# A change to a kernel

A Trainium2 kernel in raw Bass. Each change is traced through the code before it is run; then its result is given, and at the end why.

## The inputs

From the reference program:

~~~python
D_MODEL = 1024
BATCH = 1
SEQ = 1024
DEPTH = 1
DEC_BATCH = 8
DEC_SEQ = 1
PAST_LEN = 8192
PAGE_SIZE = 128
D_POOL = D_MODEL // 2
D_MLSTM = D_MODEL - D_POOL
POOL_WINDOWS = (2, 4, 8, 16)
POOL_GROUPS = len(POOL_WINDOWS)
POOL_GC = D_POOL // POOL_GROUPS
POOL_BUF = max(POOL_WINDOWS) - 1
NH = 4
DH = D_MLSTM // NH
MLSTM_CHUNK = 64
D_FF = 4 * D_MODEL
IN_DIM = D_POOL + 4 * D_MLSTM + 2 * NH
ALPHA = (2.0 * DEPTH) ** 0.25
BETA = (8.0 * DEPTH) ** -0.25
LN_EPS = 1e-5
kernel_name = "hymba_pool_mlstm_deepnorm_step"
_drawn_inputs = setup_inputs
def setup_inputs(seed: int = 0) -> dict:
    key = jax.random.key(seed)
    ks = jax.random.split(key, 24)
    nrm = jax.random.normal
    f32 = jnp.float32
    x_prompt = nrm(ks[0], (BATCH, SEQ, D_MODEL), f32)
    x_sample = nrm(ks[1], (DEC_BATCH, DEC_SEQ, D_MODEL), f32)
    state_pool = nrm(ks[2], (DEPTH, DEC_BATCH, POOL_BUF, D_POOL), f32)
    state_C = 0.5 * nrm(ks[3], (DEPTH, DEC_BATCH, NH, DH, DH), f32)
    state_n = 0.5 * nrm(ks[4], (DEPTH, DEC_BATCH, NH, DH), f32)
    state_m = nrm(ks[5], (DEPTH, DEC_BATCH, NH), f32)
    w_in = nrm(ks[6], (DEPTH, D_MODEL, IN_DIM), f32) * D_MODEL ** -0.5
    i_bias = 0.1 * nrm(ks[7], (DEPTH, NH), f32)
    f_bias = jnp.broadcast_to(jnp.linspace(3.0, 6.0, NH, dtype=f32), (DEPTH, NH)) + 0.1 * nrm(ks[8], (DEPTH, NH), f32)
    b_gate = jnp.concatenate([i_bias, f_bias], axis=-1)
    w_pool = nrm(ks[9], (DEPTH, POOL_GROUPS, POOL_GC, POOL_GC), f32) * POOL_GC ** -0.5
    pool_scale = 1.0 + 0.02 * nrm(ks[10], (DEPTH, D_POOL), f32)
    w_out = nrm(ks[11], (DEPTH, D_MODEL, D_MODEL), f32) * (D_MODEL ** -0.5) * BETA
    ln1_g = 1.0 + 0.02 * nrm(ks[12], (DEPTH, D_MODEL), f32)
    ln1_b = 0.02 * nrm(ks[13], (DEPTH, D_MODEL), f32)
    w_ff1 = nrm(ks[14], (DEPTH, D_MODEL, D_FF), f32) * D_MODEL ** -0.5
    b_ff1 = 0.02 * nrm(ks[15], (DEPTH, D_FF), f32)
    w_ff2 = nrm(ks[16], (DEPTH, D_FF, D_MODEL), f32) * (D_FF ** -0.5) * BETA
    b_ff2 = 0.02 * nrm(ks[17], (DEPTH, D_MODEL), f32)
    ln2_g = 1.0 + 0.02 * nrm(ks[18], (DEPTH, D_MODEL), f32)
    ln2_b = 0.02 * nrm(ks[19], (DEPTH, D_MODEL), f32)
    return {"x_prompt": x_prompt, "x_sample": x_sample,
            "state_pool": state_pool, "state_C": state_C, "state_n": state_n, "state_m": state_m,
            "w_in": w_in, "b_gate": b_gate, "w_pool": w_pool, "pool_scale": pool_scale,
            "w_out": w_out, "ln1_g": ln1_g, "ln1_b": ln1_b, "w_ff1": w_ff1, "b_ff1": b_ff1,
            "w_ff2": w_ff2, "b_ff2": b_ff2, "ln2_g": ln2_g, "ln2_b": ln2_b}
def setup_inputs(seed=0):
    import zlib
    import numpy as np
    out = dict(_drawn_inputs(seed))
    spreads = {}
    factors = {'pool_scale': 21.752,
     'ln1_g': 2.777,
     'b_ff1': 4.704,
     'b_ff2': 18.593,
     'ln2_g': 8.333,
     'ln2_b': 8.223,
     'ln1_b': 6.832}
    for name, (base, spread) in spreads.items():
        noise = np.random.default_rng([zlib.crc32(name.encode()), seed]).standard_normal(out[name].shape)
        drawn = base * np.exp(spread * noise) if base else spread * noise
        out[name] = jnp.asarray(drawn.astype(out[name].dtype))
    for name, factor in factors.items():
        out[name] = (out[name] * factor).astype(out[name].dtype)
    return out
~~~

## The kernel

This version passes the check below. Parts that the changes do not touch are left out, as marked.

~~~python
from contextlib import ExitStack
import concourse.bass as bass
from concourse import mybir
F32, F32R = mybir.dt.float32, mybir.dt.float32r
ACT = mybir.ActivationFunctionType
ALU = mybir.AluOpType
AX = mybir.AxisListType
P = 128
SEQ, NS = 1024, 8
D = 1024
KC = D // P
NT = SEQ + NS
# ... lines 13 to 18 left out
DFF = 4 * D
FG = 512
NG = DFF // FG
HALF = NT // 2
HB = HALF // 2
NCL = 2
NSU = DFF // 256 - NCL
NOP = 7
GROUPS = ((0, 4), (4, 4), (8, 3), (11, 3))
UW = 256
# ... lines 29 to 45 left out
def build_layer(nc, a):
    ctx = ExitStack()
    with ctx:
# ... lines 49 to 56 left out
        XROW = NT * 4
# ... lines 58 to 63 left out
        XH = at("x_hi", [P, KC, NT], o_xh, F32R)
        XL = at("x_lo", [P, KC, NT], o_xl, F32R)
        Y = at("y_acc", [P, KC, NT], o_r1)
        RAW = at("w_raw", [P, 2, KC * UW], o_raw)
        WH = at("w_hi", [P, 2, KC * UW], o_wh, F32R)
        WL = at("w_lo", [P, 2, KC * UW], o_wl, F32R)
# ... lines 70 to 75 left out
        SLOT = 22528
        o_fa = o_raw + 2 * SLOT
        SR = [at(f"s_raw{q}", [P, KC, UW], o_raw + SLOT * q) for q in range(2)]
        SRL = [at(f"s_raw_lo{q}", [P, KC, UW], o_raw + SLOT * q, F32R) for q in range(2)]
        SS = [at(f"s_sum{q}", [P, 3, 4 * P], o_raw + SLOT * q + 8192) for q in range(2)]
        SSL = [at(f"s_sum_lo{q}", [P, 3, 4 * P], o_raw + SLOT * q + 8192, F32R) for q in range(2)]
        SH = [at(f"s_hi{q}", [P, 4, 4 * P], o_raw + SLOT * q + 14336, F32R) for q in range(2)]
# ... lines 83 to 89 left out
        DR = [at(f"d_raw{x}", [P, 4, 512], o_raw + 8192 * x) for x in range(9)]
# ... lines 91 to 130 left out
        CST = put("const_T", [P, 92])
        SMALL = put("small", [P, 64])
# ... lines 133 to 138 left out
        RL = at("w_raw_lo", [P, 2, KC * UW], o_raw, F32R)
# ... lines 140 to 155 left out
        HT = at("h_unit", [P, 2, NT], o_fa)
        TMP = at("up_tmp", [P, 2, HALF], o_fa + 2 * XROW)
# ... lines 158 to 166 left out
        TL = [at(f"t{x + 2}_lo", [P, 4, HALF], o_top[x] + TOP, F32R) for x in range(3)]
        TH = [at(f"t{x + 2}_hi", [P, 4, HALF], o_top[x], F32R) for x in range(3)]
        assert o_xn + 2 * TOP <= o_end and o_raw + 9 * 8192 <= o_end
        TPH = at("tq_hi", [P, 3, 2, HB], o_r1, F32R)
        TPR = at("tq_sum", [P, 3, 2, HB], o_r1 + 6208)
        TPL = at("tq_lo", [P, 3, 2, HB], o_r1 + 6208, F32R)
        IWR = at("iw_raw", [P, 4, UW], o_r1 + 12416)
        IWRL = at("iw_raw_lo", [P, 4, UW], o_r1 + 12416, F32R)
        IWH = at("iw_hi", [P, NOP, UW], o_r1 + 4 * XROW, F32R)
        IWS = at("iw_sum", [P, 3, UW], o_r1 + 6 * XROW)
# ... lines 177 to 182 stand in the diff
        NN = at("n_nat", [P, P], R["u_nat"])
        two = [ctx.enter_context(nc.psum_tensor(f"bank{i}", [P, 2, 512], F32)) for i in range(4)]
        bank = [two[i // 2][:, i % 2, :] for i in range(8)]
        PA, PC, PD = [two[2], two[0]], two[3], two[1]
        B_, S_, T_, D_, N_ = bank[3:8]
        IN_A, IN_B = bank[6][:, 0:HB], bank[7][:, 0:HB]
# ... lines 189 to 212 left out
        sn_out, qk_in, vs_in, qC_ready = sem("sn_out"), sem("qk_in"), sem("vs_in"), sem("qC_ready")
# ... lines 214 to 223 left out
        squared, var_ready, ln_rstd = stT_read, stT_ready, colT_read
        SQ0, VAR0, RSTD0 = 2, 2, 3
        xv_ready, x1_hi, x1_lo = sem("xv_ready"), sem("x1_hi"), sem("x1_lo")
        in_done, in_copied, in_added = kvT_ready, v_ready, kw_ready
        iw_sum, iw_hi, iw_lo = P_ready, E_ready, qi_ready
# ... lines 229 to 235 stand in the diff
        up_done, up_copied, up_added = sem("up_done"), sem("up_copied"), sem("up_added")
        relu_even, relu_22, sq_even, sq_22, sq_21, t_out = (
            sem("relu_even"), sem("relu_22"), sem("sq_even"), sem("sq_22"), sem("sq_21"), sem("t_out"))
        hc_out = [sem("hc_out0"), sem("hc_out1")]
        op_out = [sem(f"op_out{x}") for x in range(NOP)]
# ... lines 241 to 244 left out
        dn_done, z_copied, dn_added, combined = sem("dn_done"), sem("z_copied"), sem("dn_added"), sem("combined")
# ... lines 246 to 258 left out
        def halves(ap):
            return ap.rearrange("p (i n) -> p i n", i=2)
        def pair_sum(pp):
            return pp[:, :, 0:HB]
        B11, T4, B21, T1, T2, T3, B22 = range(NOP)
# ... lines 264 to 299 left out
        def at_unit(j, r):
            return lambda k, c: j * (2 * k) + (k * r + c)
# ... lines 302 to 307 left out
        y_d = nc.dram_tensor("x1_d", (P, KC, NT), F32, kind="Internal").ap()
        def at_pair(j, ahead=0):
            return lambda base, k, c: j * k + (base + k * (ahead - 1) + c)
# ... lines 311 to 357 left out
        G1, B1, B2, PS, BF = 0, 8, 16, 24, 28
# ... lines 359 to 411 left out
        def _(sp):
# ... lines 413 to 491 left out
            for i in range(NCL):
                s = U_FFN + i
                sp.wait_ge(lo_done, s - 1)
                sp.dma_start(wslot(RAW, s), w1_v[:, :, UW * i:UW * (i + 1)]).then_inc(raw_in[s % 2], 16)
            def load_unit(j, r):
# ... lines 497 to 512 stand in the diff
                store(j, r, T1, HT[:, 0:1, HALF:NT])
                sp.wait_ge(t_out, n(4, 3))
                store(j, r, T2, TMP[:, 1:2, :])
            def store_last(j, r):
                n = at_unit(j, r)
                sp.wait_ge(sq_21, n(1, 1))
                store(j, r, B21, HT[:, 1:2, 0:HALF])
                sp.wait_ge(t_out, n(4, 4))
                store(j, r, T4, TU[:, 1:2, :])
            def load_w(g, x, dst):
                p0, n = GROUPS[g]
                cols = slice(512 * (x in (A21, A22)), 512 * (x in (A21, A22)) + 512)
                sp.dma_start(dst, w2q_v[:, p0:p0 + n, x in (A12, A22), cols]).then_inc(dw_in[x], 16)
            def load_h(t):
                g, i, n = op_of(t)
                p0 = GROUPS[g][0]
                sp.wait_ge(op_out[i], 16 * (p0 + n))
                sp.dma_start(h_slot(t, XLS), ops_v[i, :, p0:p0 + n, :]).then_inc(dh_in[t % 3], 16)
            sp.wait_ge(lo_done, U_FFN + 2)
            load_unit(0, 0)
            for b in range(NBLK):
                sp.wait_ge(sq_c, 4 * (b + 1))
# ... lines 535 to 553 stand in the diff
            load_w(0, A21, a21_raw(0))
            load_w(0, A22, DR[1][:, :, :])
# ... lines 556 to 562 stand in the diff
            for x in range(NOP):
                sp.wait_ge(op_out[x], 16 * NSU)
            for t in range(1, NOP * len(GROUPS)):
                g, i, _ = op_of(t)
                more = g + 1 < len(GROUPS)
                sp.wait_ge(dn_done, 4 * t)
                if 3 <= t + 2 < NOP * len(GROUPS):
# ... lines 570 to 601 left out
        def _(pool):
# ... lines 603 to 711 left out
            def load_iw(j, ahead=0):
                for r in range(2):
                    pool.dma_start(IWR[:, 2 * r:2 * r + 2, :].rearrange("p q (k n) -> p (q k) n", k=2),
                                   w1_v[:, 4:8, bass.ds(j * (2 * UW) + UW * (NCL + 2 * ahead + r), P)]).then_inc(iw_in, 16)
            pool.wait_ge(xv_ready, KC * NBLK)
            for i in range(4):
                pool.dma_start(y_d[:, 2 * i:2 * i + 2, :], Y[:, 2 * i:2 * i + 2, :]).then_inc(y_out, 16)
            pool.wait_ge(y_out, DMA0 + 64)
            pool.wait_ge(t_sum, 5)
            load_iw(1)
            b11, b12, b21, b22 = (Y[:, 4 + 2 * (x // 2):6 + 2 * (x // 2), HB * (x % 2):HB * (x % 2 + 1)] for x in range(4))
            G.tensor_tensor(T1S[:, :, :], b12, b11, ALU.subtract).then_inc(iw_sum, 1)
            pool.wait_ge(iw_sum, IS0 + 1)
            G.tensor_tensor(TPR[:, 0, :, :], b22, T1S[:, :, :], ALU.subtract).then_inc(iw_sum, 1)
            G.tensor_tensor(TPR[:, 1, :, :], b22, b12, ALU.subtract).then_inc(iw_sum, 1)
            pool.wait_ge(iw_sum, IS0 + 2)
            G.tensor_tensor(TPR[:, 2, :, :], b21, TPR[:, 0, :, :], ALU.subtract).then_inc(iw_sum, 1)
            pool.wait_ge(iw_hi, IH0 + 1)
            G.tensor_tensor(TPL[:, :, :, :], TPR[:, :, :, :], TPH[:, :, :, :].bitcast(F32), ALU.subtract).then_inc(iw_lo, 1)
            pool.wait_ge(iw_hi, IH0 + 2)
# ... lines 732 to 744 stand in the diff
            pool.wait_ge(gb_in, 32)
            for t, (t0, n) in enumerate(L2T[:8]):
                if t < N_NORMED:
                    pool.wait_ge(l2_norm, 2 * t + 2)
# ... lines 749 to 757 left out
        def _(act):
# ... lines 759 to 1053 left out
            def s_hi_12(n, r, quarters=2):
                act.wait_ge(s_in[r], n(8, 16) if r == 0 else n(8, 8))
                if quarters == 1:
                    A(SH[r][:, 0, :].rearrange("p (k n) -> p k n", n=P), SR[r][:, 0:4, 0:P], ACT.Copy).then_inc(s_hi, 1)
                    return
                A(SH[r][:, 0:2, :].rearrange("p i (k n) -> p (i k) n", n=P), SR[r][:, :, 0:P], ACT.Copy).then_inc(s_hi, 1)
            def s_hi_34(n, r):
                act.wait_ge(s_sum, n(4, 2))
                A(SH[r][:, 2:4, :], SS[r][:, 0:2, :], ACT.Copy).then_inc(s_hi, 1)
            def up_unit(j, r, first=False):
# ... lines 1064 to 1098 left out
                A(HT[:, 0, :], HT[:, 0, :], ACT.Square).then_inc(sq_even, 1)
                if r:
                    iw_hi_sums(1)
                else:
                    act.wait_ge(iw_sum, IS0 + 4)
                    A(TPH[:, :, :, :], TPR[:, :, :, :], ACT.Copy).then_inc(iw_hi, 1)
                hidden_21(n, r)
            def hidden_21(n, r):
                act.wait_ge(up_done, n(7, 7))
                act.wait_ge(op_out[B21], n(16, 0))
                A(halves(HT[:, 1, 0:HALF]), pair_sum(PA[r]), ACT.Relu, bias=SMALL[:, 5 + 2 * r:6 + 2 * r]).then_inc(up_copied, 1)
                act.wait_ge(up_copied, n(4, 4))
                A(HT[:, 1, 0:HALF], HT[:, 1, 0:HALF], ACT.Square).then_inc(sq_21, 1)
            def iw_hi_raw(j, ahead=0):
                act.wait_ge(iw_sum, at_pair(j, ahead)(IS0 + 4, 4, 3))
                A(IWH[:, 0:4, :], IWR[:, :, :], ACT.Copy).then_inc(iw_hi, 1)
# ... lines 1115 to 1129 stand in the diff
                A(HT[:, 1, HALF:NT], HT[:, 1, HALF:NT], ACT.Square).then_inc(sq_22, 1)
            def hidden_even(n, r):
# ... lines 1132 to 1188 stand in the diff
            def w_hi_part(t):
                g, i, n = op_of(t)
                if i in (0, 1, 2):
                    act.wait_ge(dw_in[(A11, A22, A12)[i]], 16 * (g + 1))
                else:
                    act.wait_ge(d_sum, 4 * g + (2, 3, 2, 4)[i - 3])
                if t == 0:
                    act.wait_ge(up_done, 7 * (NSU - 1) + 4)
                elif t < 3:
                    act.wait_ge(up_done, 7 * (NSU - 1) + 6)
                else:
                    act.wait_ge(dn_done, 4 * (t - 2))
                A(w_hi_slot(t), DR[w_home(t)][:, 0:n, :], ACT.Copy).then_inc(dw_hi, 1)
            def h_hi_part(t):
                act.wait_ge(dh_in[t % 3], 16 * (t // 3 + 1))
                if t == 1:
                    act.wait_ge(d_sum, 2)
                A(h_slot(t, XH), h_slot(t, XLS), ACT.Copy).then_inc(dh_hi, 1)
# ... lines 1207 to 1306 left out
        def _(dve):
# ... lines 1308 to 1834 left out
            def s_lo_12(n, r, quarters=2):
                dve.wait_ge(s_hi, n(5, 1))
                dve.wait_ge(s_sum, n(4, 4))
                if quarters == 1:
                    V.tensor_tensor(SRL[r][:, 0:4, 0:P], SR[r][:, 0:4, 0:P],
                                    SH[r][:, 0, :].bitcast(F32).rearrange("p (k n) -> p k n", n=P), ALU.subtract).then_inc(s_lo, 1)
                    return
                V.tensor_tensor(SRL[r][:, :, 0:P], SR[r][:, :, 0:P],
                                SH[r][:, 0:2, :].bitcast(F32).rearrange("p i (k n) -> p (i k) n", n=P), ALU.subtract).then_inc(s_lo, 1)
            def s_lo_34(n, r):
                dve.wait_ge(s_hi, n(5, 2))
                V.tensor_tensor(SSL[r][:, 0:2, :], SS[r][:, 0:2, :], SH[r][:, 2:4, :].bitcast(F32), ALU.subtract).then_inc(s_lo, 1)
            def s_lo_5(n, r):
                dve.wait_ge(s_hi, n(5, 3))
                V.tensor_tensor(SRL[r][:, 0:4, P:2 * P], SR[r][:, 0:4, P:2 * P],
                                SH[r][:, 0, :].bitcast(F32).rearrange("p (k n) -> p k n", n=P), ALU.subtract).then_inc(s_lo, 1)
            def s_lo_6(n, r):
                dve.wait_ge(s_hi, n(5, 4))
                V.tensor_tensor(SSL[r][:, 2, :], SS[r][:, 2, :], SH[r][:, 1, :].bitcast(F32), ALU.subtract).then_inc(s_lo, 1)
            def s_lo_7(n, r):
# ... lines 1855 to 1882 stand in the diff
                dve.wait_ge(up_done, n(7, 2))
                dve.wait_ge(up_copied, n(4, 1))
                dve.wait_ge(op_out[B11], n(16, 0))
                dve.wait_ge(t_out, n(4, 0))
                V.tensor_tensor(halves(HT[:, 0, 0:HALF]), halves(TMP[:, 0, :]), pair_sum(PC), ALU.add).then_inc(up_added, 1)
                s_lo_6(n, r)
# ... lines 1889 to 1891 left out
                if r:
                    iw_sums(1)
                dve.wait_ge(up_done, n(7, 5))
                dve.wait_ge(up_copied, n(4, 3))
                dve.wait_ge(op_out[B22], n(16, 0))
                V.tensor_tensor(halves(HT[:, 1, HALF:NT]), halves(TMP[:, 0, :]), pair_sum(PA[r]), ALU.add).then_inc(up_added, 1)
                s_lo_34(m, 1 - r)
                dve.wait_ge(up_done, n(7, 6))
                dve.wait_ge(up_copied, n(4, 2))
# ... lines 1901 to 1908 stand in the diff
                dve.wait_ge(sq_even, n(1, 1))
                dve.wait_ge(op_out[T3], n(16, 0))
                if first:
                    dve.wait_ge(hc_out[0], 32)
                V.tensor_tensor(TU[:, 0, :], h22, h12, ALU.subtract).then_inc(t_out, 1)
                dve.wait_ge(t_out, n(4, 1))
                V.tensor_tensor(h12, h12, h11, ALU.subtract).then_inc(t_out, 1)
                dve.wait_ge(up_added, n(3, 3))
                dve.wait_ge(t_out, n(4, 2))
                V.tensor_tensor(TMP[:, 1, :], h22, h12, ALU.subtract).then_inc(t_out, 1)
                dve.wait_ge(t_out, n(4, 3))
# ... lines 1920 to 1988 stand in the diff
                    d_sums(0, 2)
                    d_sums(0, 1)
                hidden_sums(n)
            def d_sums(g, x):
                n = GROUPS[g][1]
                a11, a22, a12, a21 = DR[0][:, 0:n, :], DR[1][:, 0:n, :], DR[5][:, 0:n, :], a21_raw(g)
                s1, s2, s4, s3 = DR[3][:, 0:n, :], DR[7][:, 0:n, :], DR[8][:, 0:n, :], DR[a21_home(g)][:, 0:n, :]
                free = {1: 4, 3: 5, 4: 7}.get(x)
                if free and g:
                    dve.wait_ge(dn_done, 4 * (NOP * (g - 1) + free))
                if x == 1:
                    dve.wait_ge(dw_in[A21], 16 * (g + 1))
                    dve.wait_ge(dw_in[A22], 16 * (g + 1))
                    if g == 0:
                        dve.wait_ge(up_done, 7 * NSU)
                    V.tensor_tensor(s1, a21, a22, ALU.add).then_inc(d_sum, 1)
# ... lines 2005 to 2035 left out
            def d_add(t, m):
# ... lines 2037 to 2039 left out
                dve.wait_ge(dn_done, 4 * t + m + 1)
                if i in Z_OF:
                    y = halves(Z[:, Z_OF[i], m, :])
                    if g == 1:
                        dve.wait_ge(z_copied, copy_no[i, m])
                    else:
# ... lines 2046 to 2051 stand in the diff
                    stt(y, y, ALPHA, pair_sum(PM[m]), ALU.mult, ALU.add).then_inc(dn_added, 1)
                else:
                    V.tensor_tensor(y, y, pair_sum(PM[m]), ALU.add).then_inc(dn_added, 1)
            def combine_first():
                dve.wait_ge(dn_added, add_no[NOP * 3 + 2, 3])
                y11 = quad(0)
                V.tensor_tensor(y11, y11, Z[:, 0, :, :], ALU.add).then_inc(combined, 1)
            def combine_t1():
                dve.wait_ge(dn_added, add_no[NOP * 3 + 3, 3])
# ... lines 2061 to 2063 left out
            def combine_t2():
                dve.wait_ge(dn_added, add_no[NOP * 3 + 4, 3])
# ... lines 2066 to 2150 left out
            s_lo_12(at_unit(0, 0), 0)
# ... lines 2152 to 2155 left out
            s_lo_34(at_unit(0, 0), 0)
# ... lines 2157 to 2163 left out
            with dve.Fori(1, NSU // 2 - 1) as j:
                up_first(j)
                up_second(j)
            up_first(NSU // 2 - 1)
# ... lines 2168 to 2174 stand in the diff
            h_lo_part(2)
            d_add(1, 2)
            d_sums(0, 3)
            d_add(1, 3)
# ... lines 2179 to 2181 left out
            for t in range(2, NOP * len(GROUPS)):
                g, i, _ = op_of(t)
                more = t + 2 < NOP * len(GROUPS)
# ... lines 2185 to 2241 left out
        def _(pe):
# ... lines 2243 to 2350 left out
            def seven(u):
# ... lines 2352 to 2354 left out
                sum_lo = lambda x: lambda k: place(WL, u, x)[:, P * k:P * (k + 1)]
                raw_lo = lambda x: lambda k: wslot(RL, u)[:, 4 * (x % 2) + k, P * (x // 2):P * (x // 2 + 1)]
                x_of = lambda half, b: (lambda k: XH[:, 4 * half + k, blk(b)], lambda k: XL[:, 4 * half + k, blk(b)])
                t_of = lambda x: (lambda k: t_at(x, False, k), lambda k: t_at(x, True, k))
                def product(b, w_hi, w_lo, xs, start, stop):
                    for k in range(4):
                        o = bank[b][:, 0:BLK]
                        mm(o, w_hi(k), xs[0](k), start and k == 0, False)
                        mm(o, w_hi(k), xs[1](k), False, False)
                        last = mm(o, w_lo(k), xs[0](k), False, stop and k == 3)
                    return last
# ... lines 2366 to 2523 left out
            def product(out, w_hi, w_lo, x_hi_, x_lo_, start, stop, n_done=1, first_half=None, second_half=None):
                for i in range(2):
                    if i and first_half is not None:
                        last.then_inc(first_half, 1)
                    if i and second_half is not None:
                        pe.wait_ge(*second_half)
                    o, ns = out[:, i, 0:HB], slice(HB * i, HB * (i + 1))
                    for k in range(4):
                        mm(o, w_hi(k), x_hi_[:, k, ns], start and k == 0, False)
                        mm(o, w_hi(k), x_lo_[:, k, ns], False, False)
                        last = mm(o, w_lo(k), x_hi_[:, k, ns], False, stop and k == 3)
                last.then_inc(up_done, n_done)
            X11, X12, X21, X22 = ((XH[:, 4 * (x // 2):4 * (x // 2) + 4, HALF * (x % 2):HALF * (x % 2 + 1)],
                                   XL[:, 4 * (x // 2):4 * (x // 2) + 4, HALF * (x % 2):HALF * (x % 2 + 1)]) for x in range(4))
            XT2, XT3, XT4 = ((TH[x][:, :, :], TL[x][:, :, :]) for x in range(3))
            def up_unit(j, r, first=False):
                n = at_unit(j, r)
                hi = lambda x: lambda k: SH[r][:, x, P * k:P * (k + 1)]
                sum_lo = lambda x: lambda k: SSL[r][:, x, P * k:P * (k + 1)]
                raw_lo = lambda x: lambda k: SRL[r][:, 4 * (x % 2) + k, P * (x // 2):P * (x // 2 + 1)]
# ... lines 2544 to 2572 left out
            def unit_parts(r):
                hi = lambda x: lambda k: SH[r][:, x, P * k:P * (k + 1)]
                sum_lo = lambda x: lambda k: SSL[r][:, x, P * k:P * (k + 1)]
                raw_lo = lambda x: lambda k: SRL[r][:, 4 * (x % 2) + k, P * (x // 2):P * (x // 2 + 1)]
                return hi, sum_lo, raw_lo
            Q11, QT1, Q21, Q22 = ((XH[:, 4 + 2 * (x // 2):6 + 2 * (x // 2), HB * (x % 2):HB * (x % 2 + 1)],
                                   XL[:, 4 + 2 * (x // 2):6 + 2 * (x // 2), HB * (x % 2):HB * (x % 2 + 1)]) for x in range(4))
            QT2, QT3, QT4 = ((TPH[:, x, :, :], TPL[:, x, :, :]) for x in range(3))
            W11, W12, WS3, W22 = ((IWH[:, x, :], IWRL[:, x, :]) for x in range(4))
            WS1, WS2, WS4 = ((IWH[:, 4 + x, :], IWSL[:, x, :]) for x in range(3))
            def inner(out, w, x, start, stop):
                for k in range(2):
                    cs = slice(P * k, P * (k + 1))
                    mm(out, w[0][:, cs], x[0][:, k, :], start and k == 0, False)
                    mm(out, w[0][:, cs], x[1][:, k, :], False, False)
                    last = mm(out, w[1][:, cs], x[0][:, k, :], False, stop and k == 1)
                last.then_inc(in_done, 1)
            def up_first(j):
                n, q = at_unit(j, 0), at_pair(j)
                hi, sum_lo, raw_lo = unit_parts(0)
# ... lines 2593 to 2603 stand in the diff
                pe.wait_ge(in_added, q(AD0, N_AD, 1))
# ... lines 2605 to 2627 stand in the diff
                pe.wait_ge(s_lo, n(5, 1))
                pe.wait_ge(up_copied, n(4, -4))
                product(PA[1], hi(0), raw_lo(0), *X11, True, False, n_done=2)
                pe.wait_ge(s_lo, n(5, 2))
                pe.wait_ge(up_added, n(3, 0))
                product(PD, hi(3), sum_lo(1), *X12, True, False)
                pe.wait_ge(up_copied, n(4, 1))
                product(PA[1], hi(2), sum_lo(0), *XT2, False, False)
                pe.wait_ge(s_lo, n(5, 4))
                pe.wait_ge(up_copied, n(4, 2))
                product(PD, hi(1), sum_lo(2), *X22, False, True)
# ... lines 2639 to 2646 stand in the diff
                pe.wait_ge(dw_lo, t + 1)
                pe.wait_ge(dh_lo, t + 1)
                for m in range(4):
                    cs = slice(P * m, P * (m + 1))
                    if t == 0:
                        if m == 1:
                            pe.wait_ge(up_added, 3 * NSU)
                        elif m == 3:
                            pe.wait_ge(up_copied, 4 * NSU)
# ... lines 2656 to 2659 left out
                    for x in range(2):
                        o, ns = PM[m][:, x, 0:HB], slice(HB * x, HB * (x + 1))
# ... lines 2662 to 2753 left out
~~~

## The check

Each version is built for the chip and then run in the instruction-level simulator with its race detector on. The run must end, and the outputs must be finite and agree with the reference within bounds. A version can fail by a data race, a semaphore race, a deadlock, NaN or inf, wrong values, a read of memory that it has not written, or a refusal by the build. The simulator fills memory that was never written with NaN and refuses most reads of bytes that still belong to an earlier tile. The race detector takes semaphore waits and drains, with what follows from them, as order. Queue order serves between TensorE's matmuls and transposes, except in the row-tile case below; on another engine it does not order a compute instruction's write after an earlier compute instruction's read, whatever the distance. It also counts as data races, when nothing orders them, two engines on one PSUM bank and 32-partition quadrant, reads included; two matmuls from different row tiles of one tiling mode into one bank and quadrant; and two Pool instructions in which different Q7 cores both read or both write the same 16 partitions, the cores being counted from each operand's start partition. A wait on an engine's compute instruction covers its earlier compute instructions. Most reads of SBUF or PSUM bytes last written under another tensor's name are refused, padding included.

## Change 1, to the kernel above

~~~diff
--- before.py
+++ after.py
@@ -177,6 +177,7 @@
         IWSL = at("iw_sum_lo", [P, 3, UW], o_r1 + 6 * XROW, F32R)
         UPB = at("up_b", [P, HALF], o_r1 + 7 * XROW)
         T1S = Y[:, 7, HALF:NT].rearrange("p (i n) -> p i n", i=2)
+        UPA = Y[:, 7, HALF:NT]
         OUT = [at(f"out{x}", [P, D], o_raw + 6 * 8192 + 4096 * x) for x in range(3)]
         GB = at("ln2_gb", [P, 2, D], o_raw + 6 * 8192 + 12288)
         UN = at("u_nat", [P, 4 * P], R["state_qC"] + 32)
@@ -229,7 +230,7 @@
         y_out, iw_in, y_in = c_in, qk_in, vs_in
         IN0 = CP0 = AD0 = IS0 = IL0 = NH * NCH // 2
         IH0, DMA0 = NH * NCH, 64
-        N_IN, N_AD, N_CP = 8, 5, 2
+        N_IN, N_AD, N_CP = 9, 6, 2
         bf_ready, sq_c = sem("bf_ready"), sem("sq_c")
         s_in, s_hi, s_sum, s_lo = [sem("s_in0"), sem("s_in1")], sem("s_hi"), sem("s_sum"), sem("s_lo")
         t_sum, t_hi, t_lo = sem("t_sum"), sem("t_hi"), sem("t_lo")
@@ -497,16 +498,19 @@
                 sp.dma_start(SR[r][:, :, :], w1_v[:, :, bass.ds(j * (2 * UW) + UW * (NCL + r), UW)]).then_inc(s_in[r], 16)
             def store(j, r, x, src):
                 sp.dma_start(ops_v[x, :, bass.ds(j * 2 + r, 1), :], src).then_inc(op_out[x], 16)
-            def store_unit(j, r):
+            def store_squares(j, r):
                 n = at_unit(j, r)
-                if j and r:
+                even_first = j > 0 and r == 0
+                if even_first:
                     sp.wait_ge(sq_even, n(1, 1))
                     store(j, r, B11, HT[:, 0:1, 0:HALF])
                 sp.wait_ge(sq_22, n(1, 1))
                 store(j, r, B22, HT[:, 1:2, HALF:NT])
-                if not (j and r):
+                if not even_first:
                     sp.wait_ge(sq_even, n(1, 1))
                     store(j, r, B11, HT[:, 0:1, 0:HALF])
+            def store_sums(j, r):
+                n = at_unit(j, r)
                 sp.wait_ge(t_out, n(4, 1))
                 store(j, r, T3, TU[:, 0:1, :])
                 sp.wait_ge(t_out, n(4, 2))
@@ -535,19 +539,22 @@
                 sp.dma_start(hs_v[:, 0:4, blk(b)], hc(b)).then_inc(hc_out[b % 2], 16)
             sp.wait_ge(gemm_done, N_OUT + 12)
             load_unit(0, 1)
-            store_unit(0, 0)
+            store_squares(0, 0)
             for j in range(1, NSU // 2):
                 sp.wait_ge(up_done, j * 14 - 7)
                 load_unit(j, 0)
+                store_sums(j - 1, 0)
                 store_last(j - 1, 0)
-                store_unit(j - 1, 1)
+                store_squares(j - 1, 1)
                 sp.wait_ge(up_done, j * 14)
                 load_unit(j, 1)
+                store_sums(j - 1, 1)
                 store_last(j - 1, 1)
-                store_unit(j, 0)
+                store_squares(j, 0)
             u0 = 7 * (NSU - 1)
             sp.wait_ge(up_done, u0)
             load_w(0, A11, DR[0][:, :, :])
+            store_sums(NSU // 2 - 1, 0)
             store_last(NSU // 2 - 1, 0)
             sp.wait_ge(up_done, u0 + 2)
             load_h(0)
@@ -556,7 +563,8 @@
             load_h(1)
             sp.wait_ge(up_done, u0 + 4)
             load_h(2)
-            store_unit(NSU // 2 - 1, 1)
+            store_squares(NSU // 2 - 1, 1)
+            store_sums(NSU // 2 - 1, 1)
             sp.wait_ge(up_done, u0 + 7)
             load_w(0, A12, DR[5][:, :, :])
             store_last(NSU // 2 - 1, 1)
@@ -732,13 +740,15 @@
             pool.wait_ge(up_done, NOP + 2)
             G.tensor_tensor(XL[:, 4:6, HB:HALF], T1S[:, :, :], XH[:, 4:6, HB:HALF].bitcast(F32), ALU.subtract).then_inc(iw_lo, 1)
             with pool.Fori(1, NSU // 2 - 1) as j:
-                pool.wait_ge(in_done, at_pair(j)(IN0, N_IN, 7))
+                pool.wait_ge(in_done, at_pair(j)(IN0, N_IN, 8))
                 load_iw(j, 1)
-            pool.wait_ge(in_done, at_pair(NSU // 2 - 1)(IN0, N_IN, 7))
-            for i in range(3):
-                pool.dma_start(Y[:, 2 * i:2 * i + 2, :], y_d[:, 2 * i:2 * i + 2, :]).then_inc(y_in, 16)
-            pool.wait_ge(up_added, 3 * (NSU - 1) + 1)
-            pool.dma_start(Y[:, 6:8, :], y_d[:, 6:8, :]).then_inc(y_in, 16)
+            pool.wait_ge(in_done, at_pair(NSU // 2 - 1)(IN0, N_IN, 8))
+            pool.wait_ge(up_done, NOP * NSU)
+            for n_done, i in ((0, 2), (4, 0), (8, 1), (8, 3)):
+                if n_done:
+                    pool.wait_ge(dn_done, n_done)
+                rows, cols = slice(4 * (i // 2), 4 * (i // 2) + 4), slice(HALF * (i % 2), HALF * (i % 2 + 1))
+                pool.dma_start(Y[:, rows, cols], y_d[:, rows, cols]).then_inc(y_in, 16)
             pool.wait_ge(dn_done, 4 * NOP * len(GROUPS))
             for i, name in enumerate(("ln2_g", "ln2_b")):
                 pool.dma_start(GB[:, i, :], a[name][0:1, :].to_broadcast([P, D])).then_inc(gb_in, 16)
@@ -1115,15 +1125,6 @@
             def iw_hi_sums(j, ahead=0):
                 act.wait_ge(iw_sum, at_pair(j, ahead)(IS0 + 4, 4, 4))
                 A(IWH[:, 4:7, :], IWS[:, :, :], ACT.Copy).then_inc(iw_hi, 1)
-            def up_start(j, r, n):
-                A(SMALL[:, 4 + 2 * r:6 + 2 * r], CST[:, bass.ds(j * 4 + (BF + 2 * NCL + 2 * r), 2)], ACT.Copy).then_inc(bf_ready, 1)
-                act.wait_ge(up_done, n(7, 1))
-                act.wait_ge(up_added, n(3, 0))
-                A(halves(TMP[:, 0, :]), pair_sum(PA[r]), ACT.Copy).then_inc(up_copied, 1)
-                act.wait_ge(s_sum, n(4, 3))
-                A(SH[r][:, 0, :].rearrange("p (k n) -> p k n", n=P), SR[r][:, 0:4, P:2 * P], ACT.Copy).then_inc(s_hi, 1)
-                act.wait_ge(s_sum, n(4, 4))
-                A(SH[r][:, 1, :], SS[r][:, 2, :], ACT.Copy).then_inc(s_hi, 1)
             def hidden_22(n, r):
                 A(HT[:, 1, HALF:NT], HT[:, 1, HALF:NT], ACT.Relu, bias=SMALL[:, 5 + 2 * r:6 + 2 * r]).then_inc(relu_22, 1)
                 act.wait_ge(relu_22, n(1, 1))
@@ -1132,57 +1133,56 @@
                 A(HT[:, 0, :], HT[:, 0, :], ACT.Relu, bias=SMALL[:, 4 + 2 * r:5 + 2 * r]).then_inc(relu_even, 1)
                 act.wait_ge(relu_even, n(1, 1))
                 A(HT[:, 0, :], HT[:, 0, :], ACT.Square).then_inc(sq_even, 1)
-            def up_first(j):
-                n, m, q, r = at_unit(j, 0), at_unit(j, 1), at_pair(j), 0
-                up_start(j, r, n)
+            def up_start(j, r, n):
+                A(SMALL[:, 4 + 2 * r:6 + 2 * r], CST[:, bass.ds(j * 4 + (BF + 2 * NCL + 2 * r), 2)], ACT.Copy).then_inc(bf_ready, 1)
+                act.wait_ge(up_done, n(7, 1))
+                act.wait_ge(up_added, n(3, -2))
+                act.wait_ge(iw_lo, IL0 + 2)
+                A(halves(UPA), pair_sum(PA[r]), ACT.Copy).then_inc(up_copied, 1)
+                act.wait_ge(s_sum, n(4, 3))
+                A(SH[r][:, 0, :].rearrange("p (k n) -> p k n", n=P), SR[r][:, 0:4, P:2 * P], ACT.Copy).then_inc(s_hi, 1)
+                act.wait_ge(s_sum, n(4, 4))
+                A(SH[r][:, 1, :], SS[r][:, 2, :], ACT.Copy).then_inc(s_hi, 1)
                 act.wait_ge(up_done, n(7, 3))
-                act.wait_ge(op_out[T2], n(16, 0))
-                act.wait_ge(t_out, n(4, 0))
-                A(halves(TMP[:, 1, :]), pair_sum(PA[r]), ACT.Copy).then_inc(up_copied, 1)
-                A(SH[r][:, 2, :].rearrange("p (k n) -> p k n", n=P), SR[r][:, 4:8, P:2 * P], ACT.Copy).then_inc(s_hi, 1)
-                act.wait_ge(in_done, q(IN0, N_IN, 4))
-                act.wait_ge(up_added, n(3, -2))
-                A(UPB[:, HB:HALF], IN_B, ACT.Copy).then_inc(in_copied, 1)
-                s_hi_12(m, 1, 1)
-                act.wait_ge(up_done, n(7, 4))
-                act.wait_ge(up_added, n(3, 1))
-                A(halves(TMP[:, 0, :]), pair_sum(PD), ACT.Copy).then_inc(up_copied, 1)
-                s_hi_34(m, 1)
-                act.wait_ge(bf_ready, n(1, 1))
-                act.wait_ge(up_added, n(3, 2))
-                hidden_22(n, r)
-                act.wait_ge(up_added, n(3, 3))
-                act.wait_ge(in_added, q(AD0, N_AD, 4))
-                hidden_even(n, r)
-                act.wait_ge(in_done, q(IN0, N_IN, 7))
-                A(UPB[:, 0:HB], IN_A, ACT.Copy).then_inc(in_copied, 1)
-                hidden_21(n, r)
-            def up_second(j, last=False):
-                n, m, r = at_unit(j, 1), at_unit(j, 2), 1
-                up_start(j, r, n)
-                act.wait_ge(up_done, n(7, 3))
-                act.wait_ge(up_added, n(3, 1))
+                act.wait_ge(up_added, n(3, 0))
                 A(halves(TMP[:, 0, :]), pair_sum(PD), ACT.Copy).then_inc(up_copied, 1)
                 act.wait_ge(up_done, n(7, 4))
                 act.wait_ge(op_out[T2], n(16, 0))
                 act.wait_ge(t_out, n(4, 0))
                 A(halves(TMP[:, 1, :]), pair_sum(PA[r]), ACT.Copy).then_inc(up_copied, 1)
                 A(SH[r][:, 2, :].rearrange("p (k n) -> p k n", n=P), SR[r][:, 4:8, P:2 * P], ACT.Copy).then_inc(s_hi, 1)
+            def up_first(j):
+                n, m, q, r = at_unit(j, 0), at_unit(j, 1), at_pair(j), 0
+                up_start(j, r, n)
+                act.wait_ge(in_done, q(IN0, N_IN, 4))
+                A(UPB[:, HB:HALF], IN_B, ACT.Copy).then_inc(in_copied, 1)
+                s_hi_12(m, 1, 1)
+                s_hi_34(m, 1)
+                act.wait_ge(bf_ready, n(1, 1))
+                act.wait_ge(up_added, n(3, 2))
+                act.wait_ge(in_added, q(AD0, N_AD, 3))
+                hidden_even(n, r)
+                act.wait_ge(up_added, n(3, 3))
+                hidden_22(n, r)
+                act.wait_ge(in_done, q(IN0, N_IN, 8))
+                A(UPB[:, 0:HB], IN_A, ACT.Copy).then_inc(in_copied, 1)
+                hidden_21(n, r)
+            def up_second(j, last=False):
+                n, m, r = at_unit(j, 1), at_unit(j, 2), 1
+                up_start(j, r, n)
                 if not last:
+                    iw_hi_raw(j, 1)
+                    iw_hi_sums(j, 1)
                     s_hi_12(m, 0, 1)
-                    iw_hi_raw(j, 1)
+                    s_hi_34(m, 0)
                 else:
                     w_hi_part(0)
+                    h_hi_part(0)
                 act.wait_ge(bf_ready, n(1, 1))
                 act.wait_ge(up_added, n(3, 2))
+                hidden_22(n, r)
+                act.wait_ge(up_added, n(3, 3))
                 hidden_even(n, r)
-                if not last:
-                    s_hi_34(m, 0)
-                    iw_hi_sums(j, 1)
-                else:
-                    h_hi_part(0)
-                act.wait_ge(up_added, n(3, 3))
-                hidden_22(n, r)
                 if last:
                     w_hi_part(1)
                 hidden_21(n, r)
@@ -1855,28 +1855,6 @@
                 dve.wait_ge(s_hi, n(5, 5))
                 V.tensor_tensor(SRL[r][:, 4:8, P:2 * P], SR[r][:, 4:8, P:2 * P],
                                 SH[r][:, 2, :].bitcast(F32).rearrange("p (k n) -> p k n", n=P), ALU.subtract).then_inc(s_lo, 1)
-            def iw_sums(j, ahead=0):
-                q = at_pair(j, ahead)
-                if ahead == 0:
-                    dve.wait_ge(iw_sum, IS0 + 4)
-                dve.wait_ge(iw_in, q(DMA0, 32, 32))
-                a11, a12, a21, a22 = (IWR[:, x, :] for x in range(4))
-                s1, s2, s4 = (IWS[:, x, :] for x in range(3))
-                V.tensor_tensor(s1, a21, a22, ALU.add).then_inc(iw_sum, 1)
-                dve.wait_ge(iw_sum, q(IS0 + 4, 4, 1))
-                V.tensor_tensor(s2, s1, a11, ALU.subtract).then_inc(iw_sum, 1)
-                V.tensor_tensor(a21, a11, a21, ALU.subtract).then_inc(iw_sum, 1)
-                dve.wait_ge(iw_sum, q(IS0 + 4, 4, 2))
-                V.tensor_tensor(s4, a12, s2, ALU.subtract).then_inc(iw_sum, 1)
-            def iw_los(j, ahead=0):
-                q = at_pair(j, ahead)
-                if ahead == 0:
-                    dve.wait_ge(iw_lo, IL0 + 2)
-                dve.wait_ge(iw_sum, q(IS0 + 4, 4, 4))
-                dve.wait_ge(iw_hi, q(IH0 + 2, 2, 1))
-                V.tensor_tensor(IWRL[:, :, :], IWR[:, :, :], IWH[:, 0:4, :].bitcast(F32), ALU.subtract).then_inc(iw_lo, 1)
-                dve.wait_ge(iw_hi, q(IH0 + 2, 2, 2))
-                V.tensor_tensor(IWSL[:, :, :], IWS[:, :, :], IWH[:, 4:7, :].bitcast(F32), ALU.subtract).then_inc(iw_lo, 1)
             def up_unit(j, r, first=False):
                 n, m = at_unit(j, r), at_unit(j, r + 1)
                 s_lo_5(n, r)
@@ -1901,8 +1879,6 @@
                 dve.wait_ge(op_out[T1], n(16, 0))
                 V.tensor_tensor(halves(HT[:, 0, HALF:NT]), halves(TMP[:, 1, :]), pair_sum(PD), ALU.add).then_inc(up_added, 1)
                 hidden_sums(n, first)
-                if r:
-                    iw_los(1)
             def hidden_sums(n, first=False):
                 h11, h12, h21, h22 = HT[:, 0, 0:HALF], HT[:, 0, HALF:NT], HT[:, 1, 0:HALF], HT[:, 1, HALF:NT]
                 dve.wait_ge(sq_22, n(1, 1))
@@ -1920,69 +1896,86 @@
                 dve.wait_ge(sq_21, n(1, 1))
                 dve.wait_ge(op_out[T4], n(16, 0))
                 V.tensor_tensor(TU[:, 1, :], h21, TMP[:, 1, :], ALU.subtract).then_inc(t_out, 1)
+            def iw_sums(j, ahead=0):
+                q = at_pair(j, ahead)
+                dve.wait_ge(iw_sum, IS0 + 4)
+                dve.wait_ge(iw_in, q(DMA0, 32, 32))
+                a11, a12, a21, a22 = (IWR[:, x, :] for x in range(4))
+                s1, s2, s4 = (IWS[:, x, :] for x in range(3))
+                V.tensor_tensor(s1, a21, a22, ALU.add).then_inc(iw_sum, 1)
+                dve.wait_ge(iw_sum, q(IS0 + 4, 4, 1))
+                V.tensor_tensor(s2, s1, a11, ALU.subtract).then_inc(iw_sum, 1)
+                V.tensor_tensor(a21, a11, a21, ALU.subtract).then_inc(iw_sum, 1)
+                dve.wait_ge(iw_sum, q(IS0 + 4, 4, 2))
+                V.tensor_tensor(s4, a12, s2, ALU.subtract).then_inc(iw_sum, 1)
+            def iw_los(j):
+                q = at_pair(j)
+                dve.wait_ge(iw_sum, q(IS0 + 4, 4, 4))
+                dve.wait_ge(iw_lo, q(IL0 + 2, 2, 0))
+                dve.wait_ge(iw_hi, q(IH0 + 2, 2, 1))
+                V.tensor_tensor(IWRL[:, :, :], IWR[:, :, :], IWH[:, 0:4, :].bitcast(F32), ALU.subtract).then_inc(iw_lo, 1)
+                dve.wait_ge(iw_hi, q(IH0 + 2, 2, 2))
+                V.tensor_tensor(IWSL[:, :, :], IWS[:, :, :], IWH[:, 4:7, :].bitcast(F32), ALU.subtract).then_inc(iw_lo, 1)
+            def hidden_12(n):
+                dve.wait_ge(up_done, n(7, 5))
+                dve.wait_ge(up_copied, n(4, 3))
+                dve.wait_ge(op_out[T1], n(16, 0))
+                V.tensor_tensor(halves(HT[:, 0, HALF:NT]), halves(TMP[:, 1, :]), pair_sum(PD), ALU.add).then_inc(up_added, 1)
+            def hidden_22(n, r, n_half):
+                dve.wait_ge(up_copied, n(4, 2))
+                dve.wait_ge(op_out[B22], n(16, 0))
+                dve.wait_ge(in_done, n_half)
+                V.tensor_tensor(HT[:, 1, HALF:HALF + HB], TMP[:, 0, 0:HB], PA[r][:, 0, 0:HB], ALU.add).then_inc(in_added, 1)
+                dve.wait_ge(up_done, n(7, 6))
+                V.tensor_tensor(HT[:, 1, HALF + HB:NT], TMP[:, 0, HB:HALF], PA[r][:, 1, 0:HB], ALU.add).then_inc(up_added, 1)
             def up_first(j):
                 n, m, q = at_unit(j, 0), at_unit(j, 1), at_pair(j)
                 h11a, h11b = HT[:, 0, 0:HB], HT[:, 0, HB:HALF]
+                iw_los(j)
                 s_lo_5(n, 0)
+                s_lo_6(n, 0)
                 dve.wait_ge(in_done, q(IN0, N_IN, 1))
                 dve.wait_ge(up_copied, n(4, 1))
                 dve.wait_ge(op_out[B11], n(16, 0))
                 dve.wait_ge(t_out, n(4, 0))
-                V.tensor_tensor(h11a, TMP[:, 0, 0:HB], IN_A, ALU.add).then_inc(in_added, 1)
+                V.tensor_tensor(h11a, UPA[:, 0:HB], IN_A, ALU.add).then_inc(in_added, 1)
                 dve.wait_ge(in_done, q(IN0, N_IN, 2))
                 dve.wait_ge(in_added, q(AD0, N_AD, 1))
                 V.tensor_tensor(h11a, h11a, IN_B, ALU.add).then_inc(in_added, 1)
-                s_lo_6(n, 0)
                 s_sums(m, 1)
                 dve.wait_ge(in_done, q(IN0, N_IN, 3))
-                V.tensor_tensor(h11b, TMP[:, 0, HB:HALF], IN_A, ALU.add).then_inc(up_added, 1)
+                V.tensor_tensor(h11b, UPA[:, HB:HALF], IN_A, ALU.add).then_inc(up_added, 1)
                 s_lo_7(n, 0)
                 s_lo_12(m, 1, 1)
+                hidden_12(n)
                 dve.wait_ge(in_done, q(IN0, N_IN, 5))
+                dve.wait_ge(up_added, n(3, 1))
+                V.tensor_tensor(h11b, h11b, IN_B, ALU.add).then_inc(in_added, 1)
+                dve.wait_ge(in_done, q(IN0, N_IN, 6))
                 dve.wait_ge(in_copied, q(CP0, N_CP, 1))
                 V.tensor_tensor(UPB[:, HB:HALF], UPB[:, HB:HALF], IN_A, ALU.add).then_inc(in_added, 1)
-                dve.wait_ge(up_done, n(7, 5))
-                dve.wait_ge(up_copied, n(4, 3))
-                dve.wait_ge(op_out[B22], n(16, 0))
-                V.tensor_tensor(halves(HT[:, 1, HALF:NT]), halves(TMP[:, 0, :]), pair_sum(PA[0]), ALU.add).then_inc(up_added, 1)
-                dve.wait_ge(in_done, q(IN0, N_IN, 6))
-                dve.wait_ge(up_added, n(3, 1))
-                V.tensor_tensor(h11b, h11b, IN_B, ALU.add).then_inc(in_added, 1)
+                hidden_22(n, 0, q(IN0, N_IN, 7))
                 s_lo_34(m, 1)
-                dve.wait_ge(up_done, n(7, 6))
-                dve.wait_ge(up_copied, n(4, 2))
-                dve.wait_ge(op_out[T1], n(16, 0))
-                V.tensor_tensor(halves(HT[:, 0, HALF:NT]), halves(TMP[:, 1, :]), pair_sum(PD), ALU.add).then_inc(up_added, 1)
                 hidden_sums(n)
             def up_second(j, last=False):
                 n, m, q = at_unit(j, 1), at_unit(j, 2), at_pair(j)
                 s_lo_5(n, 1)
                 dve.wait_ge(up_copied, n(4, 1))
                 dve.wait_ge(in_copied, q(CP0, N_CP, 2))
-                dve.wait_ge(in_added, q(AD0, N_AD, 3))
+                dve.wait_ge(in_added, q(AD0, N_AD, 4))
                 dve.wait_ge(op_out[B11], n(16, 0))
                 dve.wait_ge(t_out, n(4, 0))
-                V.tensor_tensor(HT[:, 0, 0:HALF], TMP[:, 0, :], UPB[:, :], ALU.add).then_inc(up_added, 1)
+                V.tensor_tensor(HT[:, 0, 0:HALF], UPA, UPB[:, :], ALU.add).then_inc(up_added, 1)
                 s_lo_6(n, 1)
                 if not last:
+                    iw_sums(j, 1)
                     s_sums(m, 0)
                 s_lo_7(n, 1)
+                hidden_22(n, 1, q(IN0, N_IN, 9))
+                hidden_12(n)
                 if not last:
                     s_lo_12(m, 0, 1)
-                    iw_sums(j, 1)
-                dve.wait_ge(up_done, n(7, 5))
-                dve.wait_ge(up_copied, n(4, 3))
-                dve.wait_ge(op_out[T1], n(16, 0))
-                V.tensor_tensor(halves(HT[:, 0, HALF:NT]), halves(TMP[:, 1, :]), pair_sum(PD), ALU.add).then_inc(up_added, 1)
-                dve.wait_ge(up_copied, n(4, 2))
-                dve.wait_ge(op_out[B22], n(16, 0))
-                dve.wait_ge(in_done, q(IN0, N_IN, 8))
-                V.tensor_tensor(HT[:, 1, HALF:HALF + HB], TMP[:, 0, 0:HB], PA[1][:, 0, 0:HB], ALU.add).then_inc(in_added, 1)
-                dve.wait_ge(up_done, n(7, 6))
-                V.tensor_tensor(HT[:, 1, HALF + HB:NT], TMP[:, 0, HB:HALF], PA[1][:, 1, 0:HB], ALU.add).then_inc(up_added, 1)
-                if not last:
                     s_lo_34(m, 0)
-                    iw_los(j, 1)
                 else:
                     w_lo_part(0)
                     h_lo_part(0)
@@ -2046,6 +2039,8 @@
                         dve.wait_ge(dn_added, add_no[t - NOP, m])
                 else:
                     y = halves(quad(Y_OF[i], m))
+                    if g == 0 and m == 0:
+                        dve.wait_ge(y_in, DMA0 + {T4: 16, B21: 32, B22: 64}[i])
                     if g:
                         dve.wait_ge(dn_added, add_no[t - NOP, m])
                 if g == 0:
@@ -2168,7 +2163,6 @@
             up_second(NSU // 2 - 1, last=True)
             w_lo_part(1)
             h_lo_part(1)
-            dve.wait_ge(y_in, DMA0 + 64)
             d_add(1, 0)
             w_lo_part(2)
             d_add(1, 1)
@@ -2593,11 +2587,12 @@
                 pe.wait_ge(s_lo, n(5, 1))
                 pe.wait_ge(up_copied, n(4, -4))
                 product(PA[0], hi(0), raw_lo(0), *X11, True, False, n_done=2)
-                pe.wait_ge(up_added, n(3, -2))
+                pe.wait_ge(s_lo, n(5, 2))
+                pe.wait_ge(up_added, n(3, 0))
+                product(PD, hi(3), sum_lo(1), *X12, True, False)
                 pe.wait_ge(iw_lo, q(IL0 + 2, 2, 1))
                 inner(IN_A, W11, Q11, True, False)
                 inner(IN_B, W12, Q21, True, True)
-                pe.wait_ge(s_lo, n(5, 2))
                 pe.wait_ge(up_copied, n(4, 1))
                 product(PA[0], hi(2), sum_lo(0), *XT2, False, False)
                 pe.wait_ge(iw_lo, q(IL0 + 2, 2, 2))
@@ -2605,23 +2600,20 @@
                 inner(IN_A, WS2, QT2, False, False)
                 pe.wait_ge(in_added, q(AD0, N_AD, 2))
                 inner(IN_B, WS1, QT1, True, False)
-                pe.wait_ge(up_added, n(3, 0))
-                product(PD, hi(3), sum_lo(1), *X12, True, False)
+                pe.wait_ge(s_lo, n(5, 4))
+                pe.wait_ge(up_copied, n(4, 2))
+                product(PD, hi(1), sum_lo(2), *X22, False, True)
+                pe.wait_ge(in_copied, q(CP0, N_CP, 1))
+                inner(IN_B, WS4, Q22, False, True)
                 pe.wait_ge(up_added, n(3, 1))
                 inner(IN_A, WS3, QT3, False, False)
-                pe.wait_ge(s_lo, n(5, 3))
-                pe.wait_ge(up_copied, n(4, 2))
-                product(PA[0], hi(0), raw_lo(2), *XT3, False, False)
-                pe.wait_ge(in_copied, q(CP0, N_CP, 1))
-                inner(IN_B, WS4, Q22, False, True)
-                pe.wait_ge(s_lo, n(5, 4))
                 pe.wait_ge(up_copied, n(4, 3))
-                product(PD, hi(1), sum_lo(2), *X22, False, True)
-                pe.wait_ge(in_added, q(AD0, N_AD, 3))
+                product(PA[0], hi(0), raw_lo(2), *XT3, False, False, first_half=in_done)
+                pe.wait_ge(in_added, q(AD0, N_AD, 4))
                 inner(IN_A, W22, QT4, False, True)
                 pe.wait_ge(s_lo, n(5, 5))
-                pe.wait_ge(up_added, n(3, 2))
-                product(PA[0], hi(2), raw_lo(3), *XT4, False, True)
+                pe.wait_ge(in_added, q(AD0, N_AD, 5))
+                product(PA[0], hi(2), raw_lo(3), *XT4, False, True, second_half=(up_added, n(3, 3)))
             def up_second(j):
                 n, q = at_unit(j, 1), at_pair(j)
                 hi, sum_lo, raw_lo = unit_parts(1)
@@ -2639,8 +2631,8 @@
                 pe.wait_ge(up_copied, n(4, 3))
                 product(PA[1], hi(0), raw_lo(2), *XT3, False, False, first_half=in_done)
                 pe.wait_ge(s_lo, n(5, 5))
-                pe.wait_ge(in_added, q(AD0, N_AD, 5))
-                product(PA[1], hi(2), raw_lo(3), *XT4, False, True, second_half=(up_added, n(3, 3)))
+                pe.wait_ge(in_added, q(AD0, N_AD, 6))
+                product(PA[1], hi(2), raw_lo(3), *XT4, False, True, second_half=(up_added, n(3, 2)))
             def down_op(t):
                 g, i, nk = op_of(t)
                 w_hi, w_lo, h_hi_, h_lo_ = w_hi_slot(t), w_lo_slot(t), h_slot(t, XH), h_slot(t, XL)
~~~

### Trace

1. The diff, in order.
 - `UPA` views `Y[:, 7, HALF:NT]`, the bytes of `T1S`, under the name y_acc.
 - `N_IN, N_AD` become 9 and 6.
 - SP splits `store_unit` into `store_squares` and `store_sums`, and moves the sums behind the next load.
 - Pool waits for in_done 8 instead of 7, and reloads Y by quadrant on `y_in`, paced by `dn_done`.
 - ACT `up_start`, `up_first` and `up_second` are reordered.
 - DVE moves `iw_los` to the head of `up_first`, adds `hidden_12` and `hidden_22`, and waits for `y_in` inside `d_add`. One `y_in` wait for `DMA0 + 64` is removed.
 - PE reorders `up_first` and renumbers the waits of `up_second`.

2. Counts per pair.
 - in_done on PE: W11 1, W12 2, WS2 3, WS1 4, WS4 5, WS3 6, `first_half=in_done` 7, W22 8, then 9 in `up_second`. This equals N_IN.
 - in_added: two h11a adds 1 and 2, h11b 3, UPB 4, `hidden_22` 5, then 6 in `up_second`. This equals N_AD.
 - up_done: 2+1+1+1+1+1 = 7.
 - up_added in `up_first`: h11b 1, `hidden_12` 2, `hidden_22` 3. In `up_second`: 1, `hidden_22` 2, `hidden_12` 3. The waits `second_half=(up_added, n(3, 3))` and `n(3, 2)` match.

3. Can ACT overwrite `T1S` in `UPA` too early? Pool's last `T1S` read increments iw_lo to IL0+2, and ACT has `act.wait_ge(iw_lo, IL0 + 2)`. For reuse, `n(3, -2)` is the first up_added of the previous unit. For u=3 that is 7, the h11b add after h11a, so UPA's readers are done; for u=4 it is 10, the UPA+UPB add. Closed.

4. PSUM.
 - PD is written for X12 after `up_added n(3, 0)`, and for X22 after `up_copied n(4, 2)`.
 - PA[0] is copied at up_copied 1 and 3, and PE waits for each. `hidden_22` reads half 0 (bank 4) while PE writes half 1 (bank 5). XT4 half 0 waits for in_added 5 and half 1 for up_added 3.
 - IN_A (bank 6): write 3 waits for in_added 1, write 6 for up_added 1, write 8 for in_added 4. Across pairs, `up_added n(3, 0)` includes the UPB consumer, which waited for in_copied 2.
 - IN_B (bank 7): write 4 waits for in_added 2 and write 5 for in_copied 1.
 No same-bank pair is left unordered here.

5. SBUF hazards.
 - TMP[:, 0] is rewritten after all three previous up_added. TMP[:, 1] waits for T2's store and `t_out n(4, 0)`.
 - SH slot 0 is replaced after up_done 2 and slot 2 after up_done 4, so hi(0) and hi(2) have been consumed.
 - IWR is reloaded after in_done 8, which is W22, its last reader. The later `iw_sums` is ordered through iw_in: for j=1, ahead=1 it waits for 64+32+32 = 128, and two loads of 32 over 64 give 128.
 - `iw_los(1)` waits for IS0+8, IL0+2, IH0+3 and IH0+4. `iw_sums(1)` and the raw and sum copies of the up_unit stage supply the pair's share.
 - h22 and h12 are rewritten after the stores and `t_out n(4, 0)`.
 These close.

6. Is there a cycle through the SP stores? For j=1, `store_sums(0, 0)` follows `load_unit(1, 0)` and needs t_out from a unit already computed. ACT in unit u waits for the T2 store of u-1. For u=3 SP reaches it after up_done 21, which unit 2 produces without unit 3. `store_squares` takes even first only for j>0, r=0, matching ACT's `hidden_even` then `hidden_22` there. DVE's `s_sums(m, 0)` needs `load_unit(j+1, 0)`, which waits only for unit 2j and its squares. For the last pair SP stores sums(6,0), squares(6,1), sums(6,1) in turn. No cycle appears.

7. Y reload, bytes. Do live buffers sit beneath? Rows 0 to 3 hold tq and iw_raw, rows 4 and 5 iw_hi, row 6 iw_sum, row 7 UPB and UPA. Pool waits for in_done 8 of pair 6 and `up_done` 98. PE's last half waited for up_added 2 of unit 13, after the UPA+UPB read. The old contents are therefore dead.

8. Y reload, semaphore. Four Pool DMAs each add 16 to the one `y_in`:
 `for n_done, i in ((0, 2), (4, 0), (8, 1), (8, 3)):` with only `pool.wait_ge(dn_done, n_done)` between them.
 DVE formerly used one total, `DMA0 + 64`, which no mixture can fake. Now it waits for `DMA0 + {T4: 16, B21: 32, B22: 64}[i]`. Does dn_done 4 imply that the first DMA has landed? dn_done counts PE's down products. Op 0 finishes at 4 from weights and h alone; nothing printed makes it wait for y_in. `d_add(1, 0)` first waits for `dn_done, 4 * t + m + 1` = 5, so at the `DMA0 + 16` wait the second DMA may already have been issued, its condition being 4.

9. Could queue order separate them? The Trainium skill's DMA page says each transfer's 16 increments come from engines finishing independently, that two in-flight DMAs sharing one semaphore can pass an intermediate threshold early, and that the same queue does not order completion. With 10 increments from the first DMA and 6 from the second, DVE passes 16 while part of quadrant 2 is still being written. The same holds for 32: on the printed waits the two DMAs released at dn_done 8 can be in flight when `d_add(2, 0)`, after dn_done 9, waits for 32. The B22 wait for 64 is a full total and is sound.

10. Could an earlier order rescue the 16? Op 0 has a Z destination or otherwise no y_in entry (the map holds only T4, B21, B22), so no y_in wait precedes dn_done 4. PE's omitted lines in `down_op` could hold only PM reuse waits; none printed touches y_in. The intermediate waits stay open to different increments.

11. Weighing. The reordered pipeline closes everywhere printed; its riskiest access is UPA over T1S, closed by `IL0 + 2`. The remaining fault is the shared `y_in` with thresholds 16 and 32 while later DMAs may already be incrementing. That ambiguity stands whatever the simulator's timing, and with it comes an unordered read of Y. The forecast is a semaphore race, with some doubt over how strictly the detector treats DMAs of one queue.

Verdict before the run: it fails with a semaphore race (chance of passing: 30 in 100).

### Result

The version failed with a semaphore race.

~~~text
SemaphoreRace: DVE (I-3706) waits for semaphore $159 vs_in >= 80, which can be met by Pool (I-880) (incremented it to 80) and also by Pool (I-882) (incremented it to 96): on hardware the wait may pass after either.
~~~

## Trying a fix

Step 8 found it: `vs_in` is `y_in`, 80 is `DMA0 + 16`, and I-880 and I-882 are Pool's first two reloads. Each reload must be issued only after the earlier ones have landed. Waiting in Pool's loop also cures `DMA0 + 32` and keeps DVE's per-quadrant waits.

~~~diff
--- before.py
+++ after.py
@@ -745,7 +745,8 @@
             pool.wait_ge(in_done, at_pair(NSU // 2 - 1)(IN0, N_IN, 8))
             pool.wait_ge(up_done, NOP * NSU)
-            for n_done, i in ((0, 2), (4, 0), (8, 1), (8, 3)):
+            for x, (n_done, i) in enumerate(((0, 2), (4, 0), (8, 1), (8, 3))):
                 if n_done:
                     pool.wait_ge(dn_done, n_done)
+                    pool.wait_ge(y_in, DMA0 + 16 * x)
                 rows, cols = slice(4 * (i // 2), 4 * (i // 2) + 4), slice(HALF * (i % 2), HALF * (i % 2 + 1))
                 pool.dma_start(Y[:, rows, cols], y_d[:, rows, cols]).then_inc(y_in, 16)
~~~

Pool now waits for 80, 96 and 112 before the second, third and fourth reload, so each later increment follows those that DVE's waits for 80 and 96 count; 128 remains the full total. The reloads need nothing from DVE beyond what `dn_done` needs, so no cycle arises. The remaining risk is a second fault in the reordered pipeline or in left-out lines, which the first message could have hidden. Chance of passing: 83 in 100.

The patched version passed the check.

The pass confirms that Pool's waits for 80, 96 and 112 close the reported race and end in no deadlock; nothing was run on a chip. It does not show that each wait is needed. "Each reload must be issued only after the earlier ones have landed" is too strong: the fourth may overlap the third, since of DVE's waits only that for 128 counts either. The wait for 112 is surplus order and gives up that overlap.

## Why change 1 failed

An increment that a wait did not count is safe if it is ordered after the wait, or after the increments that the wait counted; this is the rule on semaphore waits, not a matter of timing. `dn_done` gave neither order. Before the change the one wait for `DMA0 + 64` counted all four reloads, so no later reload was left to race with it.

The Trainium skill's DMA page states that with two DMAs in flight on one semaphore a wait can pass before the first has landed, so T4 could add to stale Y on a chip (not run).

The trace in hindsight. Steps 8 and 9 decided it and hold. The result settles the doubt in step 11 about DMAs of one queue.

Step 9 also named the wait for 32 against the DMAs released at `dn_done` 8. The message does not reach it; the patched version closes it with Pool's wait for 96 before the third reload, though no run tested that wait alone.

Step 10 rested partly on left-out lines of `down_op` and of the Z map. The passes in steps 3 to 7 agree with the patched version's pass, which leaves those lines as they were.

To carry over. When one wait for the total of several DMAs on a shared semaphore is split into waits for partial totals, check that each DMA beyond a partial total is issued only after that total has arrived; progress on another semaphore does not by itself show that.
